# Two-layer transformer with attention, convolution, feed-forward and eight routed experts

A Trainium2 kernel in raw Bass, and a series of changes to it. Each change is traced through the code, then its result is given.

Weights stream as numbered units through a ring of six slots: SP loads `RAW`, ACT rounds it into `WH`, DVE puts the remainder into `WL`, and PE multiplies with both parts. The semaphores `raw_ready`, `rounded`, `split` and `unit_used` order these steps by absolute counts. Activations take a similar path: PE transposes into PSUM, ACT scales into `TMP`, and DVE splits into `HTH` and `HTL`, counted by `te_t`, `te_a`, `te_h` and `te_l`. After two layers a loop over eight experts reads each row count, picks a width with `by_width`, gathers rows in blocks of 128 by matmul with `SEL`, and stores the expert's rows to `ybuf`. Many SBUF tiles share addresses in turn, such as `MACC` and `OA`.

## The inputs

The reference program's inputs, by name, type and shape:

~~~text
x: float32 [1, 512, 1024]
c: float32 [1, 1024]
w_mod: float32 [2, 1024, 6144]
b_mod: float32 [2, 6144]
w_in: float32 [2, 1024, 2470]
b_fgate: float32 [2, 6]
w_conv: float32 [2, 3, 256]
q_norm_g: float32 [2, 256]
kv_norm_g: float32 [2, 256]
w_uq: float32 [2, 256, 576]
w_ukv: float32 [2, 256, 768]
head_norm_g: float32 [2, 1024]
w_o: float32 [2, 1024, 1024]
ln1_g: float32 [2, 1024]
ln1_b: float32 [2, 1024]
ln2_g: float32 [2, 1024]
ln2_b: float32 [2, 1024]
ffn_w_gate: float32 [1, 1024, 2816]
ffn_w_up: float32 [1, 1024, 2816]
ffn_w_down: float32 [1, 2816, 1024]
router_w: float32 [1, 1024, 8]
exp_w_gate: float32 [1, 8, 1024, 3584]
exp_w_up: float32 [1, 8, 1024, 3584]
exp_w_down: float32 [1, 8, 3584, 1024]
~~~

## The kernel

This version passes the check below. Parts that the changes do not touch are left out, as marked.

~~~python
import concourse.bass as bass
from concourse import mybir
from contextlib import ExitStack
P = 128
T, D = 512, 1024
TC, DC = T // P, D // P
NL = 2
HEADS, HD = 6, 64
KQ_MLA = 96
ROPE = 32
IN_W = 2470
FF, FE, NE = 2816, 3584, 8
EPS_LN, EPS_RMS = 1e-5, 1e-6
ALPHA = (2 * NL) ** 0.25
BIG = 1e30
Z0 = 3 * HEADS * HD
ZF, ZB, ZC, ZH, ZQ, ZK, ZR_ = 0, 6, 262, 518, 774, 1030, 1286
ZW = IN_W - Z0
C_ID, C_ONE, C_TRI, C_STRI, C_MASK, C_COS, C_SIN, C_IOTA, C_REV, C_ROW, C_EPS = (
    0, 128, 256, 384, 512, 640, 704, 768, 1280, 1288, 1296)
C_W = 1300
RING = 6
UNIT = 1024
PER_LAYER = 20 + 4 + 8
FFN_G, EXP_G = FF // 256, FE // 256
BASE = [0, PER_LAYER + 6 * FFN_G]
SWI_BASE = [PER_LAYER, BASE[1] + PER_LAYER]
WIDTHS = [P, 192, 256, 320, 384, 448, 512]
O_CHUNKS = [slice(0, 2), slice(2, 6, 3), slice(6, 8), slice(3, 5)]
O_ORDER = [0, 1, 2, 5, 6, 7, 3, 4]
def program(nc, a, out, ybuf):
    fp32, f32r, i32, u32 = mybir.dt.float32, mybir.dt.float32r, mybir.dt.int32, mybir.dt.uint32
    ACT, ALU, AX = mybir.ActivationFunctionType, mybir.AluOpType, mybir.AxisListType
    ds = bass.ds
    MUL, ADD, SUB, MAX, MIN = ALU.mult, ALU.add, ALU.subtract, ALU.max, ALU.min
    ctx = ExitStack()
    with ctx:
# ... lines 38 to 48 left out
        def sem(name):
            if name not in sems:
                sems[name] = ctx.enter_context(nc.semaphore(name))
            return sems[name]
        X = at("X", [P, TC, D], fp32)
        XL = at("XL", [P, TC, D], f32r, start)
        HTH = at("HTH", [P, DC, T], f32r)
        hth_at = start + 16384
        HTL = at("HTL", [P, DC, T], f32r)
        htl_at = hth_at + 16384
        RAW = [at(f"RAW{i}", [P, UNIT], fp32) for i in range(RING)]
        WH = [at(f"WH{i}", [P, UNIT], f32r) for i in range(RING)]
        WL = [at(f"WL{i}", [P, UNIT], f32r) for i in range(RING)]
        CST = at("CST", [P, C_W], fp32)
        TMP = at("TMP", [P, 2, T], fp32)
        xg_at = used[0]
        GB = at("GB", [P, 2, D], fp32)
        XG = at("XG", [P, D], fp32, xg_at)
        ident = CST[:, C_ID:C_ID + P]
        ones = CST[:, C_ONE:C_ONE + P]
        VROW = at("VROW", [32, P], fp32)
        CACT = at("CACT", [P, DC], fp32)
        VCOL = at("VCOL", [P, 24], fp32)
        MODC = at("MODC", [P, 2 * NL * 2, DC], fp32)
        BF = at("BF", [P, NL, HEADS], fp32)
        sel_at = used[0]
        FG = at("FG", [P, 4, TC * HEADS], fp32)
        SS = at("SS", [P, 2, 64], fp32)
        KRO = at("KRO", [P, TC, ROPE], fp32)
        RTK = at("RTK", [P, 4, 64], fp32)
        SEL = at("SEL", [P, TC, P], f32r, sel_at)
        assert used[0] - sel_at >= 4 * TC * P
        NM = at("NM", [P, 2, TC], fp32)
        RSUM = at("RSUM", [P, 2, TC], fp32)
        RD = at("RD", [P, 2, TC], fp32)
        BNS = at("BNS", [P, 2, 12], fp32)
        MV = at("MV", [P, 2, 2], fp32)
        LNS = at("LNS", [P, 2, 2], fp32)
        RW = at("RW", [P, DC, NE], fp32)
        RWH = at("RWH", [P, DC, NE], f32r)
        RWL = at("RWL", [P, DC, NE], f32r)
        RT8 = at("RT8", [P, 10, TC * NE], fp32)
        RT1 = at("RT1", [P, 8, TC], fp32)
        PLACE = at("PLACE", [P, TC, NE + 1], fp32)
        CNT = at("CNT", [P, NE], i32)
        ROWI = at("ROWI", [P, 2, TC], u32)
        ZERO = at("ZERO", [P, 512], f32r)
        arena = used[0]
        QA = at("QA", [P, HEADS, TC, KQ_MLA], fp32)
        KA = at("KA", [P, HEADS, TC, KQ_MLA], fp32)
        VA = at("VA", [P, HEADS, TC, HD], fp32)
        zr_at = used[0]
        ZR = at("ZR", [P, TC, ZW], fp32)
        oa_at = used[0]
        OA = at("OA", [P, TC, 16, HD], fp32)
        assert used[0] <= nc.sbuf_usable_end, (used[0], nc.sbuf_usable_end)
        MACC = [at(f"MACC{i}", [P, D], fp32, oa_at + 4096 * i) for i in range(2)]
        MODW = [at(f"MODW{i}", [P, D], fp32, oa_at + 4096 * (2 + i)) for i in range(2)]
        CN = at("CN", [P, TC, 512], fp32, htl_at + 8192)
        U1 = at("U1", [P, TC, 256], fp32, hth_at + 8192)
        U2 = at("U2", [P, TC, 256], fp32, hth_at + 12288)
        QT = [at(f"QT{i}", [P, T], fp32, hth_at + 8192 + 2048 * i) for i in range(2)]
        KT = [at(f"KT{i}", [P, T], fp32, hth_at + 12288 + 2048 * i) for i in range(2)]
        SQ = [at(f"SQ{i}", [P, TC, KQ_MLA], fp32, zr_at + 3072 * i) for i in range(2)]
        SK = [at(f"SK{i}", [P, TC, KQ_MLA], fp32, zr_at + 3072 * i + 1536) for i in range(2)]
        PR = [at(f"PR{i}", [P, T], fp32, zr_at + 6144 + 2048 * i) for i in range(2)]
        PTS = [at(f"PTS{i}", [P, T], fp32, zr_at + 10240 + 2048 * i) for i in range(2)]
        RTMP = at("RTMP", [P, 4, HEADS * TC * 16], fp32, zr_at + 14336)
        WCV = at("WCV", [P, 3, 256], fp32, oa_at + 8192)
        OSQ = at("OSQ", [P, TC, D], fp32, arena)
        ACC = at("ACC", [P, DC, T], fp32, arena)
        HAH = at("HAH", [P, 2, T], f32r, arena + 16384)
        HAL = at("HAL", [P, 2, T], f32r, arena + 20480)
        SIL = at("SIL", [P, 2, T], fp32, arena + 24576)
        LT = [at(f"LT{i}", [P, D], fp32, arena + 16384 + 4096 * i) for i in range(2)]
        LNR = at("LNR", [P, 2, D], fp32, arena + 24576)
        YT = at("YT", [P, TC, D], fp32, arena + 28672)
        XH = at("XH", [P, TC, D], f32r, arena + 45056)
        YG = [[at(f"YG{i}{j}", [P, D], fp32, arena + 8192 * i + 4096 * j) for j in range(2)] for i in range(2)]
        assert arena + 45056 + 16384 <= nc.sbuf_usable_end
        PS = ctx.enter_context(nc.psum_tensor("PS", [P, 8, 512], fp32))
# ... lines 130 to 142 left out
        def load(eng, c, d6, src, k, n):
            if c >= RING:
                eng.wait_ge(split, c - RING + 1 + RING * d6)
            dst = RAW[c % RING][:, 0:k * n].rearrange("p (k n) -> p k n", k=k)
            eng.dma_start(dst, src).then_inc(raw_ready[c % RING], 16)
        def round_unit(eng, c, d6, n=UNIT):
            s = c % RING
            eng.wait_ge(raw_ready[s], 16 * (c // RING + 1 + d6))
            if c >= RING:
                eng.wait_ge(unit_used, c - RING + 1 + RING * d6)
            eng.activation(WH[s][:, 0:n], RAW[s][:, 0:n], ACT.Copy).then_inc(rounded, 1)
        def rest_unit(eng, c, d6, n=UNIT):
            s = c % RING
            eng.wait_ge(rounded, c + 1 + RING * d6)
            eng.tensor_tensor(WL[s][:, 0:n], RAW[s][:, 0:n], WH[s][:, 0:n].bitcast(fp32), SUB).then_inc(split, 1)
        def win_cols(c):
            return min(512, IN_W - 512 * c)
        UP_COLS = [480, 96, 512, 256]
        def unit_cols(l, n):
            if n < 20:
                return 2 * win_cols(n // 4)
            return 2 * UP_COLS[n - 20] if n < 24 else UNIT
        te_t, te_a, te_h, te_l = sem("te_transposed"), sem("te_scaled"), sem("te_rounded"), sem("te_split")
        TE = {}
# ... lines 167 to 169 left out
        TE_X = 28 * NL
        def te_scale(eng, m, md, bank, n, scale, bias=0.0):
            eng.wait_ge(te_t, m + 1 + md)
            if m >= 2:
                eng.wait_ge(te_l, m - 1 + md)
            eng.activation(TMP[:, m % 2, 0:n], PS[:, bank, 0:n], ACT.Identity, bias=bias, scale=scale).then_inc(te_a, 1)
        def te_split(eng, m, md, k, n):
            eng.wait_ge(te_a, m + 1 + md)
            eng.tensor_copy(HTH[:, k, 0:n], TMP[:, m % 2, 0:n]).then_inc(te_h, 1)
            eng.wait_ge(te_h, m + 1 + md)
            eng.tensor_tensor(HTL[:, k, 0:n], TMP[:, m % 2, 0:n], HTH[:, k, 0:n].bitcast(fp32), SUB).then_inc(te_l, 1)
        def te_transposes(eng, m, bank, srcs):
            for i, s in enumerate(srcs):
                ins = eng.transpose(PS[:, bank, i * P:(i + 1) * P], s, ident)
            ins.then_inc(te_t, 1)
        sel_done, gathered, xg_a, xg_v = (sem(s) for s in ("selected", "rows_gathered", "rows_out_act", "rows_out_dve"))
        def block_select(eng, e, j):
            eng.wait_ge(gathered, 4 * e + j)
            for i in range(TC):
                ins = eng.tensor_scalar(SEL[:, i, :], CST[:, C_IOTA + j * P:C_IOTA + (j + 1) * P],
                                        PLACE[:, i, ds(e, 1)], None, ALU.is_equal)
            ins.then_inc(sel_done, 1)
        def block_gather(eng, e, j, bank):
            eng.wait_ge(sel_done, 4 * e + j + 1)
            for h in range(2):
                for i in range(TC):
                    for z, xt in enumerate((XH, XL)):
                        ins = eng.matmul(PS[:, bank + h, :], SEL[:, i, :], xt[:, i, h * 512:(h + 1) * 512],
                                         start=(i == 0 and z == 0), stop=(i == TC - 1 and z == 1))
            ins.then_inc(gathered, 1)
        def block_rows(eng, e, j, bank, h):
            eng.wait_ge(gathered, 4 * e + j + 1)
            eng.wait_ge(te_t, TE_X + 2 * (4 * e + j))
            dst, src = XG[:, h * 512:(h + 1) * 512], PS[:, bank + h, :]
            (eng.copy(dst, src) if h == 0 else eng.tensor_copy(dst, src)).then_inc(xg_v if h else xg_a, 1)
        def block_turn(eng, e, j, bank):
            for h, done in enumerate((xg_a, xg_v)):
                eng.wait_ge(done, 4 * e + j + 1)
                for k in range(4):
                    ins = eng.transpose(PS[:, bank + h, k * P:(k + 1) * P], XG[:, (4 * h + k) * P:(4 * h + k + 1) * P], ident)
                ins.then_inc(te_t, 1)
        def block_scale(eng, e, j, bank):
            for h in range(2):
                m = TE_X + 2 * (4 * e + j) + h
                eng.wait_ge(te_t, m + 1)
                eng.wait_ge(te_l, m - 1)
                for k in range(4):
                    ins = eng.activation(TMP[:, h, k * P:(k + 1) * P], PS[:, bank + h, k * P:(k + 1) * P], ACT.Identity,
                                         bias=shift_col(1, 1, 4 * h + k), scale=scale_col(1, 1, 4 * h + k))
                ins.then_inc(te_a, 1)
        def block_split(eng, e, j):
            for h in range(2):
                m = TE_X + 2 * (4 * e + j) + h
                hi, lo = (z[:, 4 * h:4 * h + 4, j * P:(j + 1) * P] for z in (HTH, HTL))
                t = TMP[:, h, :].rearrange("p (k n) -> p k n", n=P)
                eng.wait_ge(te_a, m + 1)
                eng.tensor_copy(hi, t).then_inc(te_h, 1)
                eng.wait_ge(te_h, m + 1)
                eng.tensor_tensor(lo, t, hi.bitcast(fp32), SUB).then_inc(te_l, 1)
        def no_blocks(eng, e, blocks, *counts):
            if blocks < 4:
                for s, base, k in counts:
                    eng.wait_ge(s, base + k * (4 * e + blocks))
                    eng.sem_inc(s, k * (4 - blocks))
        modw_ready = [sem("modw_ready0"), sem("modw_ready1")]
        modw_used, macc_init, macc_zero = sem("modw_used"), sem("macc_init"), sem("macc_zero")
        mod_red, mod_out = sem("mod_reduced"), sem("mod_out")
        MOD_WHEN = {(0, 0): [2], (0, 1): [3], (0, 2): [4], (0, 3): [5], (0, 4): [6, 7],
                    (1, 0): [8], (1, 1): [9], (1, 2): [10], (1, 3): [11], (1, 4): []}
        def mod_bank(c, j):
            return ((c + 1) % 2) * 4 + (2 if c < 4 else j * 2)
# ... lines 241 to 261 left out
        def mod_reduce(eng, q, bank):
            eng.wait_ge(modw_used, 8 * (q + 1))
            if q % 3 == 2:
                for h in range(2):
                    ins = eng.matmul(PS[:, bank + h, :], ones, MACC[q % 2][:, h * 512:(h + 1) * 512],
                                     start=True, stop=True)
            else:
                for j in range(DC):
                    ins = eng.matmul(PS[:, bank, j:j + 1], MACC[q % 2][:, j * P:(j + 1) * P], ones[:, 0:1],
                                     start=True, stop=True)
            ins.then_inc(mod_red, 1)
# ... lines 273 to 281 left out
        def shift_col(l, j, k):
            return MODC[:, 4 * l + 2 * j, k:k + 1]
        def scale_col(l, j, k):
            return MODC[:, 4 * l + 2 * j + 1, k:k + 1]
# ... lines 286 to 293 left out
        A = {s: sem("att_" + s) for s in ("staged", "tq", "tk", "qev", "kev", "score", "mask", "max", "exp", "tp", "pev", "pv", "rd", "oev")}
# ... lines 295 to 299 left out
        def ATT(l, g):
            return HEADS * (2 * l + g)
        def stage_head(eng, hb, h, p, K, wait):
            if wait:
                eng.wait_ge(A["tk"], hb - 1)
            eng.tensor_copy(SQ[p][:, :, 0:K], QA[:, ds(h, 1), :, 0:K])
            eng.tensor_copy(SK[p][:, :, 0:K], KA[:, ds(h, 1), :, 0:K]).then_inc(A["staged"], 1)
# ... lines 307 to 313 left out
        def att_tk(eng, hb, p, K):
            eng.wait_ge(A["qev"], hb + 1)
            for i in range(TC):
                ins = eng.transpose(PS[0:K, 6, i * P:(i + 1) * P], SK[p][:, i, 0:K], ident)
            ins.then_inc(A["tk"], 1)
# ... lines 319 to 341 left out
        def att_pe(eng, l, g):
            K, b = (HD + 2, KQ_MLA)[g], ATT(l, g)
            def head(hb, h, p, last=False, first=False):
                w = not (first and b == 0)
                att_tp(eng, hb, 0, w)
                if not last:
                    att_tq(eng, hb + 1, 1 - p, K)
                att_tp(eng, hb, 1, w)
                att_pv(eng, hb, h, 0, p, w)
                if not last:
                    att_tk(eng, hb + 1, 1 - p, K)
                att_tp(eng, hb, 2)
                att_pv(eng, hb, h, 1, p, w)
                if not last:
                    att_score(eng, hb + 1, 0, 1 - p, K)
                    att_score(eng, hb + 1, 1, 1 - p, K)
                att_tp(eng, hb, 3)
                att_pv(eng, hb, h, 2, p, w)
                if not last:
                    att_score(eng, hb + 1, 2, 1 - p, K)
                    att_score(eng, hb + 1, 3, 1 - p, K)
                att_pv(eng, hb, h, 3, p, w)
            if g == 0:
                eng.wait_ge(gate_q, 2 * (l + 1))
                eng.wait_ge(te_l, TE["c", l] + 4)
            else:
                eng.wait_ge(up_out, 16 * (l + 1))
            att_tq(eng, b, 0, K, first=True)
            att_tk(eng, b, 0, K)
            for i in range(TC):
                att_score(eng, b, i, 0, K, first=(b == 0))
            head(b, 0, 0, first=True)
            with eng.Fori(0, 2) as it:
                head(b + 1 + 2 * it, 1 + 2 * it, 1)
                head(b + 2 + 2 * it, 2 + 2 * it, 0)
            head(b + 5, 5, 1, last=True)
        def att_act(eng, l, g):
            K, b = (HD + 2, KQ_MLA)[g], ATT(l, g)
            def qev(hb, p):
                eng.wait_ge(A["tq"], hb + 1)
                eng.copy(QT[p][0:K, :], PS[0:K, 6, :]).then_inc(A["qev"], 1)
# ... lines 383 to 389 left out
            def pev(hb, i, wait=True):
                eng.wait_ge(A["tp"], 4 * hb + i + 1)
                if wait:
                    eng.wait_ge(A["pv"], 4 * hb + i - 1)
                n = (i + 1) * P
                eng.copy(PTS[i % 2][:, 0:n], PS[:, 4 + i % 2, 0:n]).then_inc(A["pev"], 1)
# ... lines 396 to 417 left out
            def kev(hb, p):
                eng.wait_ge(A["tk"], hb + 1)
                eng.tensor_copy(KT[p][0:K, :], PS[0:K, 6, :]).then_inc(A["kev"], 1)
            def soft(hb, i, p):
                eng.wait_ge(A["score"], 4 * hb + i + 1)
                diag = PS[:, i, i * P:(i + 1) * P]
                eng.tensor_tensor(diag, diag, CST[:, C_MASK:C_MASK + P], ADD).then_inc(A["mask"], 1)
                eng.wait_ge(A["mask"], 4 * hb + i + 1)
                eng.tensor_reduce(NM[:, p, i:i + 1], PS[:, i, 0:(i + 1) * P], AX.X, MAX, negate=True).then_inc(A["max"], 1)
# ... lines 427 to 507 left out
        def ln_rows(eng, n):
            l, w = divmod(n, 2)
            if w == 0:
                eng.wait_ge(A["oev"], ATT(l, 1) + HEADS)
            elif l == 0:
                eng.wait_ge(acc_done, 1)
            else:
                eng.wait_ge(y_st, CLEARED + 16 * NE)
            for j, name in enumerate((f"ln{w + 1}_g", f"ln{w + 1}_b")):
                eng.dma_start(LNR[:, j, :], a[name][l:l + 1, :].to_broadcast([P, D])).then_inc(lnr_load, 16)
        silu_done, hm_done, hh_done, hl_done = (sem(s) for s in ("silu", "h_product", "h_rounded", "h_split"))
        dpart, dtaken, acc_done = sem("down_part"), sem("down_taken"), sem("acc_done")
        y_t, y_out, y_st = sem("y_transposed"), sem("y_out"), sem("y_stored")
        CLEARED = 16 * 4
        zero_done = sem("zero_done")
        class Swi:
            def __init__(s, base, G, gb, x, e=0):
                s.base, s.G, s.gb, s.x, s.e = base, G, gb + G * e, x + e, e
            def unit(s, g, j):
                return s.base + 4 + j, s.G * s.e + g - 1
            def unit0(s, j):
                return s.base + j, s.G * s.e
            def last(s, j):
                return s.base + 4 + j, s.G * s.e + s.G - 1
        def used_at(c_d):
            c, d = c_d
            return c + 1 + RING * d
        def swi_pe(eng, sw, N, next_block=lambda sw: None):
            small = N <= 256
            xh, xl = HTH, HTL
            def gate_up(g, units, first):
                for w in range(2):
                    for half in range(2):
                        c, d = units(2 * w + half)
                        if half == 0 and not first:
                            eng.wait_ge(hm_done if w else silu_done, sw.gb + g)
                        eng.wait_ge(split, used_at((c, d)))
                        s = c % RING
# ... lines 546 to 589 left out
        def swi_act(eng, sw, N, next_block=lambda sw: None):
            def rounded_h(g):
                eng.wait_ge(hm_done, sw.gb + g + 1)
                eng.activation(HAH[:, :, 0:N], SIL[:, :, 0:N], ACT.Copy).then_inc(hh_done, 1)
            def body(g, first):
                for j in range(2):
                    round_unit(eng, *sw.unit(g, j))
                silu0(g - 1, first)
                for j in range(2, 4):
                    round_unit(eng, *sw.unit(g, j))
                if not first:
                    eng.wait_ge(unit_used, used_at(sw.unit(g - 1, 5)))
                rounded_h(g - 1)
                for j in range(4, 6):
                    round_unit(eng, *sw.unit(g, j))
            def silu0(g, first):
                if first:
                    eng.wait_ge(unit_used, used_at(sw.unit0(1)))
                else:
                    eng.wait_ge(hl_done, sw.gb + g)
                    eng.wait_ge(unit_used, used_at(sw.unit(g, 1)))
                eng.activation(SIL[:, :, 0:N], PS[:, 0:2, 0:N], ACT.Silu).then_inc(silu_done, 1)
            for j in range(4):
                round_unit(eng, *sw.unit0(j))
            body(1, True)
            with eng.Fori(2, sw.G) as g:
                body(g, False)
            silu0(sw.G - 1, False)
            eng.wait_ge(unit_used, used_at(sw.unit(sw.G - 1, 5)))
            rounded_h(sw.G - 1)
            for j in range(2):
                round_unit(eng, *sw.last(j))
            next_block(sw)
        def swi_dve(eng, sw, N, next_select=lambda sw: None, next_block=lambda sw: None):
            small = N <= 256
            def product(g):
                eng.wait_ge(silu_done, sw.gb + g + 1)
                up = PS[:, 2:4, 0:N]
                eng.tensor_tensor(SIL[:, :, 0:N], SIL[:, :, 0:N], up, MUL).then_inc(hm_done, 1)
            def low_h(g):
                eng.wait_ge(hh_done, sw.gb + g + 1)
                eng.tensor_tensor(HAL[:, :, 0:N], SIL[:, :, 0:N], HAH[:, :, 0:N].bitcast(fp32), SUB).then_inc(hl_done, 1)
            def take_down(g, units):
                for dc in range(DC):
                    eng.wait_ge(dpart, DC * (sw.gb + g) + dc + 1)
                    eng.tensor_tensor(ACC[:, dc, 0:N], ACC[:, dc, 0:N], PS[:, 4 + dc % 4, 0:N], ADD).then_inc(dtaken, 1)
            def body(g, first):
                for j in range(4):
                    rest_unit(eng, *sw.unit(g, j))
                if not first and not small:
                    take_down(g - 2, None)
                eng.wait_ge(unit_used, used_at(sw.unit0(3) if first else sw.unit(g - 1, 3)))
                product(g - 1)
                for j in range(4, 6):
                    rest_unit(eng, *sw.unit(g, j))
                low_h(g - 1)
            if not small:
                eng.memset(ACC[:, :, 0:N], 0.0).then_inc(dve_acc, 1)
                eng.wait_ge(dve_acc, sw.x + 1)
            for j in range(4):
                rest_unit(eng, *sw.unit0(j))
            body(1, True)
            with eng.Fori(2, sw.G) as g:
                body(g, False)
            if not small:
                take_down(sw.G - 2, None)
            next_select(sw)
            eng.wait_ge(unit_used, used_at(sw.unit(sw.G - 1, 3)))
            product(sw.G - 1)
            for j in range(2):
                rest_unit(eng, *sw.last(j))
            low_h(sw.G - 1)
            next_block(sw)
            if small:
                eng.wait_ge(unit_used, used_at(sw.last(1)))
                for b in range(4):
                    ins = eng.tensor_copy(ACC[:, 2 * b:2 * b + 2, 0:N],
                                          PS[:, 4 + b, :].rearrange("p (a n) -> p a n", a=2)[:, :, 0:N])
                ins.then_inc(dtaken, DC * sw.G)
            else:
                take_down(sw.G - 1, None)
            if small:
                eng.sem_inc(dve_acc, 1)
            eng.wait_ge(dtaken, DC * (sw.gb + sw.G + 1))
            eng.sem_inc(acc_done, 1)
        dve_acc, ht_done = sem("acc_cleared"), sem("h_transposed")
# ... lines 676 to 689 left out
            def turn(g):
                eng.wait_ge(hm_done, sw.gb + g + 1)
                for fc in range(2):
                    ins = eng.transpose(PS[:, 1, fc * P:(fc + 1) * P], SIL[:, 0, fc * P:(fc + 1) * P], ident)
                ins.then_inc(ht_done, 1)
# ... lines 695 to 720 left out
        def narrow_act(eng, sw):
            def silu(g, gate):
                eng.wait_ge(unit_used, gate)
                eng.activation(SIL[:, 0, 0:256], PS[:, 0, 0:256], ACT.Silu).then_inc(silu_done, 1)
            def rounded_h(g):
                eng.wait_ge(ht_done, sw.e * sw.G + g + 1)
                eng.activation(HAH[:, :, 0:P], PS[:, 1, 0:256].rearrange("p (f n) -> p f n", n=P), ACT.Copy).then_inc(hh_done, 1)
            def body(g, first):
                for j in range(2):
                    round_unit(eng, *sw.unit(g, j))
                if not first:
                    eng.wait_ge(hl_done, sw.gb + g - 1)
                silu(g - 1, used_at(sw.unit0(1) if first else sw.unit(g - 1, 1)))
                for j in range(2, 4):
                    round_unit(eng, *sw.unit(g, j))
                if not first:
                    eng.wait_ge(unit_used, used_at(sw.unit(g - 1, 5)))
                rounded_h(g - 1)
                for j in range(4, 6):
                    round_unit(eng, *sw.unit(g, j))
            for j in range(4):
                round_unit(eng, *sw.unit0(j))
            body(1, True)
            with eng.Fori(2, sw.G) as g:
                body(g, False)
            eng.wait_ge(hl_done, sw.gb + sw.G - 1)
            silu(sw.G - 1, used_at(sw.unit(sw.G - 1, 1)))
            block_rows(eng, sw.e + 1, 0, 6, 0)
            eng.wait_ge(unit_used, used_at(sw.unit(sw.G - 1, 5)))
            rounded_h(sw.G - 1)
            for j in range(2):
                round_unit(eng, *sw.last(j))
            block_scale(eng, sw.e + 1, 0, 6)
        def narrow_dve(eng, sw):
            def product(g, up):
                eng.wait_ge(silu_done, sw.gb + g + 1)
                eng.wait_ge(unit_used, up)
                eng.tensor_tensor(SIL[:, 0, 0:256], SIL[:, 0, 0:256], PS[:, 2, 0:256], MUL).then_inc(hm_done, 1)
            def low_h(g):
                eng.wait_ge(hh_done, sw.gb + g + 1)
                eng.tensor_tensor(HAL[:, :, 0:P], PS[:, 1, 0:256].rearrange("p (f n) -> p f n", n=P),
                                  HAH[:, :, 0:P].bitcast(fp32), SUB).then_inc(hl_done, 1)
            def body(g, first):
                for j in range(2):
                    rest_unit(eng, *sw.unit(g, j))
                product(g - 1, used_at(sw.unit0(3) if first else sw.unit(g - 1, 3)))
                for j in range(2, 4):
                    rest_unit(eng, *sw.unit(g, j))
                low_h(g - 1)
                for j in range(4, 6):
                    rest_unit(eng, *sw.unit(g, j))
            for j in range(4):
                rest_unit(eng, *sw.unit0(j))
            body(1, True)
            with eng.Fori(2, sw.G) as g:
                body(g, False)
            block_select(eng, sw.e + 1, 0)
            product(sw.G - 1, used_at(sw.unit(sw.G - 1, 3)))
            block_rows(eng, sw.e + 1, 0, 6, 1)
            low_h(sw.G - 1)
            for j in range(2):
                rest_unit(eng, *sw.last(j))
            block_split(eng, sw.e + 1, 0)
            eng.sem_inc(dve_acc, 1)
            eng.sem_inc(dtaken, DC * sw.G)
            eng.sem_inc(acc_done, 1)
# ... lines 787 to 789 left out
            def gu(units, g):
                for w in range(2):
                    for half in range(2):
                        load(eng, *units(2 * w + half), up[w][:, ds(e * DC + 4 * half, 4), ds(g * 256, 256)], 4, 256)
            def dn_(units, g):
                for fc in range(2):
                    load(eng, *units(4 + fc), dn[:, ds(e * 2 * sw.G + 2 * g + fc, 1), :], 1, D)
# ... lines 797 to 801 left out
        def by_width(eng, count, body, widths=WIDTHS):
            if len(widths) == 1:
                body(widths[0])
                return
            with eng.If(count <= widths[0]):
                body(widths[0])
            with eng.Else():
                by_width(eng, count, body, widths[1:])
        routed = sem("routed")
        def expert(eng, engine_body):
            with eng.Fori(0, NE) as e:
                count = eng.value_load(CNT[0:1, ds(e, 1)], min_val=0, max_val=T)
                sw = Swi(SWI_BASE[1], EXP_G, FFN_G, 1, e)
                by_width(eng, count, lambda N: engine_body(sw, e, N))
        block = ctx.enter_context(nc.Block())
        @block.sync
        def _(sp):
            sp.dma_start(CST[:, :], a["consts"]).then_inc(loads, 16)
            sp.dma_start(VROW[0:8, :], a["c"].rearrange("b (k p) -> (b k) p", p=P)).then_inc(loads, 16)
# ... lines 821 to 824 left out
            for l in range(NL):
                sp.dma_start(BF[:, l, :], a["b_fgate"][l:l + 1, :].to_broadcast([P, HEADS])).then_inc(loads, 16)
            sp.dma_start(RW[:, :, :], a["router_w"][0].rearrange("(k p) e -> p k e", p=P)).then_inc(loads, 16)
            sp.wait_ge(modw_used, 12)
# ... lines 829 to 857 left out
            def link(ins):
                step[0] += 1
                ins.then_inc(pool_step, 1)
                pool.wait_ge(pool_step, step[0])
# ... lines 862 to 886 left out
                def tap(k):
                    return WCV[:, k:k + 1, :].to_broadcast([P, TC, 256])
# ... lines 889 to 915 left out
        def _(act):
# ... lines 917 to 919 left out
            for l in range(NL):
# ... lines 921 to 933 left out
                        def heads(s, lo, hi):
                            return s[:, lo:hi].rearrange("p (h d) -> p h d", d=HD)
# ... lines 936 to 991 left out
                att_act(act, l, 1)
                act.wait_ge(A["oev"], ATT(l, 1) + HEADS)
                act.wait_ge(conv_done, l + 1)
                for i in range(TC):
# ... lines 996 to 1003 left out
                    round_unit(act, b + n, 0)
                ln_act(act, 2 * l)
                for k in range(DC):
                    te_scale(act, TE["h2", l] + k, 0, k, T, scale_col(l, 1, k), shift_col(l, 1, k))
                if l == 0:
                    swi_act(act, Swi(SWI_BASE[0], FFN_G, 0, 0), T)
            act.activation(RWH[:, :, :], RW[:, :, :], ACT.Copy).then_inc(sem("router_rounded"), 1)
            act.wait_ge(sem("route_diff"), 1)
            act.activation(RT1[:, 5, :], RT1[:, 4, :], ACT.Exp).then_inc(sem("route_exp"), 1)
            act.wait_ge(routed, 2)
            act.wait_ge(y_st, CLEARED)
            block_rows(act, 0, 0, 6, 0)
            block_scale(act, 0, 0, 6)
            def next_block(sw):
                block_rows(act, sw.e + 1, 0, 0, 0)
                block_scale(act, sw.e + 1, 0, 0)
            def body(sw, e, N):
                blocks = (N + P - 1) // P
                for j in range(1, blocks):
                    block_rows(act, e, j, 2, 0)
                    block_scale(act, e, j, 2)
                no_blocks(act, e, blocks, (xg_a, 0, 1), (te_a, TE_X, 2))
                if N == P:
                    narrow_act(act, sw)
                else:
                    swi_act(act, sw, N, next_block)
                for sb in range(blocks):
                    if N == P:
                        act.wait_ge(unit_used, used_at(sw.last(1)))
                    else:
                        act.wait_ge(y_t, 4 * e + sb + 1)
                    if sb == 0:
                        act.wait_ge(y_st, CLEARED + 16 * e)
                    ins = act.copy(YT[:, sb, 0:512], PS[:, 4 + sb % 2 * 2, :])
                    ins.then_inc(y_out, 1 if sb < blocks - 1 else 5 - blocks)
                act.wait_ge(sem("y_out_dve"), 4 * e + 8)
                act.wait_ge(y_out, 4 * e + 8)
                yv = ybuf.rearrange("(b p) d -> p b d", p=P)
                act.dma_start(yv[:, ds(4 * e, blocks), :], YT[:, 0:blocks, :]).then_inc(y_st, 16)
            expert(act, body)
            ln_act(act, 3)
            act.wait_ge(y_st, CLEARED + 16 * NE)
        @block.vector
        def _(dv):
            def link(ins):
                steps["dve"] += 1
                ins.then_inc(dve, 1)
                dv.wait_ge(dve, steps["dve"])
# ... lines 1052 to 1058 left out
            for l in range(NL):
# ... lines 1060 to 1117 left out
                dv.wait_ge(A["staged"], ATT(l, 1))
                dv.tensor_copy(KA[:, :, :, 64:96], KRO[:, :, :].unsqueeze(1).to_broadcast([P, HEADS, TC, ROPE])).then_inc(rope_done, 1)
                for n in range(24, 30):
                    rest_unit(dv, b + n, 0)
# ... lines 1122 to 1135 left out
                    rest_unit(dv, b + n, 0)
                ln_dve(dv, 2 * l, lambda i: PS[:, i::4, :], lambda i: dv.wait_ge(unit_used, b + PER_LAYER))
                for k in range(DC):
                    te_split(dv, TE["h2", l] + k, 0, k, T)
                if l == 0:
                    swi_dve(dv, Swi(SWI_BASE[0], FFN_G, 0, 0), T)
            dv.wait_ge(sem("router_rounded"), 1)
            dv.tensor_tensor(RWL[:, :, :], RW[:, :, :], RWH[:, :, :].bitcast(fp32), SUB).then_inc(sem("router_split"), 1)
            v8 = [RT8[:, j, :].rearrange("p (i e) -> p i e", e=NE) for j in range(10)]
            v1 = [RT1[:, j, :] for j in range(8)]
            def b1(j):
                return RT1[:, j, :].unsqueeze(2).to_broadcast([P, TC, NE])
            rev = CST[:, C_REV:C_REV + NE].unsqueeze(1).to_broadcast([P, TC, NE])
# ... lines 1149 to 1174 left out
                link(dv.tensor_tensor(RT8[:, 8, :], RT8[:, 6, :], RT8[:, 3 + c, :], MUL))
                link(dv.tensor_reduce(v1[2], v8[8], AX.X, ADD))
                link(dv.tensor_copy(ROWI[:, c, :], v1[2]))
            link(dv.tensor_copy(XH[:, :, :], X[:, :, :]))
            link(dv.tensor_tensor(XL[:, :, :], X[:, :, :], XH[:, :, :].bitcast(fp32), SUB))
            dv.sem_inc(routed, 1)
            block_select(dv, 0, 0)
            block_rows(dv, 0, 0, 6, 1)
            block_split(dv, 0, 0)
            def next_block(sw):
                block_rows(dv, sw.e + 1, 0, 0, 1)
                block_split(dv, sw.e + 1, 0)
            def body(sw, e, N):
                blocks = (N + P - 1) // P
                for j in range(1, blocks):
                    block_select(dv, e, j)
                    block_rows(dv, e, j, 2, 1)
                    block_split(dv, e, j)
                no_blocks(dv, e, blocks, (sel_done, 0, 1), (xg_v, 0, 1), (te_h, TE_X, 2), (te_l, TE_X, 2))
                if N == P:
                    narrow_dve(dv, sw)
                else:
                    swi_dve(dv, sw, N, lambda sw: block_select(dv, sw.e + 1, 0), next_block)
                for sb in range(blocks):
                    if N == P:
                        dv.wait_ge(unit_used, used_at(sw.last(1)))
                    else:
                        dv.wait_ge(y_t, 4 * e + sb + 1)
                    if sb == 0:
                        dv.wait_ge(y_st, CLEARED + 16 * e)
                    ins = dv.tensor_copy(YT[:, sb, 512:1024], PS[:, 5 + sb % 2 * 2, :])
                    ins.then_inc(sem("y_out_dve"), 1 if sb < blocks - 1 else 5 - blocks)
            dv.memset(ACC[:, :, :], 0.0).then_inc(sem("y_out_dve"), 4)
            dv.wait_ge(sem("y_out_dve"), 4)
# ... lines 1209 to 1218 left out
        def _(pe):
            pe.wait_ge(loads, 16 * 9)
            pe.transpose(PS[:, 0, 0:32], VROW[:, :], CST[0:32, C_ID:C_ID + 32]).then_inc(vrow_t, 1)
            mod_reduce(pe, 0, 4)
            mod_reduce(pe, 1, 6)
            pe.wait_ge(mod_out, 2)
            for l in range(NL):
                b = BASE[l]
                if l:
                    pe.wait_ge(acc_done, 1)
                    for i in range(TC):
                        for k in range(DC):
                            ins = pe.transpose(PS[:, 2 * i + k // 4, k % 4 * P:(k % 4 + 1) * P],
                                               ACC[:, k, i * P:(i + 1) * P], ident)
                        ins.then_inc(sem("ffn_t"), 1)
                    pe.wait_ge(ln_x, 8)
                for k in range(DC):
                    te_transposes(pe, TE["h1", l] + k, k, [X[:, i, k * P:(k + 1) * P] for i in range(TC)])
                pe.wait_ge(te_l, TE["h1", l] + 8)
                for c in range(5):
                    n = win_cols(c)
                    for u in range(4):
                        pe.wait_ge(split, b + 4 * c + u + 1)
                        s = (b + 4 * c + u) % RING
                        for i in range(TC):
                            if u == 0 and c >= 2:
                                pe.wait_ge(z_out, 20 * l + 4 * (c - 2) + i + 1)
                            if u == 0 and i == 2 and c:
                                pe.wait_ge(mod_out, MOD_WHEN[l, c - 1][-1] + 1)
                            for kk in range(2):
                                k = 2 * u + kk
# ... lines 1250 to 1252 left out
                                                    start=(k == 0 and j == 0), stop=(k == DC - 1 and j == 2))
                        ins.then_inc(unit_used, 1)
                    for j, q in enumerate(MOD_WHEN[l, c]):
                        if c:
                            pe.wait_ge(z_out, 20 * l + 4 * c)
                        mod_reduce(pe, q, mod_bank(c, j))
                pe.wait_ge(z_out, 20 * (l + 1))
                if l == 0:
                    pe.wait_ge(mod_out, 8)
                pe.wait_ge(gate_f, l + 1)
                for i in range(TC):
                    for j in range(i + 1):
                        w = CST[:, C_TRI:C_TRI + P] if j == i else ones
                        ins = pe.matmul(PS[:, 0, i * HEADS:(i + 1) * HEADS], w, FG[:, 3, j * HEADS:(j + 1) * HEADS],
                                        start=(j == 0), stop=(j == i))
                ins.then_inc(gate_s, 1)
                pe.wait_ge(kr_done, 2 * (l + 1))
                for k in range(4):
                    te_transposes(pe, TE["c", l] + k, 4 + k, [CN[:, i, k * P:(k + 1) * P] for i in range(TC)])
                att_pe(pe, l, 0)
                pe.wait_ge(A["oev"], ATT(l, 1))
                for j in range(4):
                    n = UP_COLS[j]
                    s = (b + 20 + j) % RING
# ... lines 1277 to 1287 left out
                att_pe(pe, l, 1)
                pe.wait_ge(A["oev"], ATT(l, 1) + HEADS)
                pe.wait_ge(on_done, 4 * (l + 1))
                for k in range(DC):
                    te_transposes(pe, TE["o", l] + k, k,
                                  [OA[:, i, 2 * k:2 * k + 2, :].rearrange("p h d -> p (h d)") for i in range(TC)])
                pe.wait_ge(te_l, TE["o", l] + 8)
                for half in range(2):
                    for u in range(4):
# ... lines 1297 to 1330 left out
            def next_block(sw):
                pe.wait_ge(hm_done, sw.gb + sw.G)
                block_gather(pe, sw.e + 1, 0, 0)
                block_turn(pe, sw.e + 1, 0, 0)
            def body(sw, e, N):
                blocks = (N + P - 1) // P
                for j in range(1, blocks):
                    if j > 1:
                        pe.wait_ge(te_a, TE_X + 2 * (4 * e + j))
                    block_gather(pe, e, j, 2)
                    block_turn(pe, e, j, 2)
                no_blocks(pe, e, blocks, (gathered, 0, 1), (te_t, TE_X, 2))
                if N > P:
                    pe.sem_inc(ht_done, EXP_G)
                pe.wait_ge(y_out, 4 * e + 4)
                pe.wait_ge(sem("y_out_dve"), 4 * e + 4)
                pe.wait_ge(te_l, TE_X + 8 * e + 8)
                if N == P:
                    narrow_pe(pe, sw)
                    return
                swi_pe(pe, sw, N, next_block)
                pe.wait_ge(acc_done, e + 2)
                for sb in range(blocks):
                    if sb >= 2:
                        pe.wait_ge(y_out, 4 * e + sb + 3)
                        pe.wait_ge(sem("y_out_dve"), 4 * e + sb + 3)
                    for k in range(DC):
                        ins = pe.transpose(PS[:, 4 + sb % 2 * 2 + k // 4, k % 4 * P:(k % 4 + 1) * P],
                                           ACC[:, k, sb * P:(sb + 1) * P], ident)
                    ins.then_inc(y_t, 1 if sb < blocks - 1 else 5 - blocks)
            expert(pe, body)
_NAMES = ['x', 'c', 'w_mod', 'b_mod', 'w_in', 'b_fgate', 'w_conv', 'q_norm_g', 'kv_norm_g', 'w_uq', 'w_ukv',
# ... lines 1363 to 1383 left out
def kernel(**inputs):
# ... lines 1385 to 1390 left out
    for name in _NAMES + ["consts"]:
        v = np.ascontiguousarray(inputs[name]) if name != "consts" else constants()
        arrays["in_" + name] = v
        aps[name] = nc.dram_tensor("in_" + name, v.shape, mb.dt.from_np(v.dtype), kind="ExternalInput").ap()
    out = nc.dram_tensor("out", (1, T, D), mb.dt.float32, kind="ExternalOutput").ap()
    ybuf = nc.dram_tensor("expert_rows", (NE * T, D), mb.dt.float32, kind="Internal").ap()
# ... lines 1397 to 1399 left out
~~~

## The check

Each version is built for the chip and then run in the instruction-level simulator with its race detector on. The run must end, and the outputs must be finite and agree with the reference within bounds. A version can fail by a data race (a PSUM bank conflict among them), a semaphore race, a deadlock, NaN or inf, wrong values, a read of memory that it has not written, or a refusal by the build. The simulator fills memory that was never written with NaN and refuses most reads of bytes that still belong to an earlier tile.

## Change 1, to the kernel above

~~~diff
--- before.py
+++ after.py
@@ -150,7 +150,7 @@
             eng.wait_ge(raw_ready[s], 16 * (c // RING + 1 + d6))
             if c >= RING:
                 eng.wait_ge(unit_used, c - RING + 1 + RING * d6)
-            eng.activation(WH[s][:, 0:n], RAW[s][:, 0:n], ACT.Copy).then_inc(rounded, 1)
+            eng.copy(WH[s][:, 0:n], RAW[s][:, 0:n]).then_inc(rounded, 1)
         def rest_unit(eng, c, d6, n=UNIT):
             s = c % RING
             eng.wait_ge(rounded, c + 1 + RING * d6)
@@ -183,8 +183,9 @@
                 ins = eng.transpose(PS[:, bank, i * P:(i + 1) * P], s, ident)
             ins.then_inc(te_t, 1)
         sel_done, gathered, xg_a, xg_v = (sem(s) for s in ("selected", "rows_gathered", "rows_out_act", "rows_out_dve"))
-        def block_select(eng, e, j):
-            eng.wait_ge(gathered, 4 * e + j)
+        def block_select(eng, e, j, first=False):
+            if not first:
+                eng.wait_ge(gathered, 4 * e + j)
             for i in range(TC):
                 ins = eng.tensor_scalar(SEL[:, i, :], CST[:, C_IOTA + j * P:C_IOTA + (j + 1) * P],
                                         PLACE[:, i, ds(e, 1)], None, ALU.is_equal)
@@ -521,8 +522,8 @@
         CLEARED = 16 * 4
         zero_done = sem("zero_done")
         class Swi:
-            def __init__(s, base, G, gb, x, e=0):
-                s.base, s.G, s.gb, s.x, s.e = base, G, gb + G * e, x + e, e
+            def __init__(s, base, G, gb, x, e=0, ahead=0):
+                s.base, s.G, s.gb, s.x, s.e, s.ahead = base, G, gb + G * e, x + e, e, ahead
             def unit(s, g, j):
                 return s.base + 4 + j, s.G * s.e + g - 1
             def unit0(s, j):
@@ -609,7 +610,7 @@
                     eng.wait_ge(hl_done, sw.gb + g)
                     eng.wait_ge(unit_used, used_at(sw.unit(g, 1)))
                 eng.activation(SIL[:, :, 0:N], PS[:, 0:2, 0:N], ACT.Silu).then_inc(silu_done, 1)
-            for j in range(4):
+            for j in range(sw.ahead, 4):
                 round_unit(eng, *sw.unit0(j))
             body(1, True)
             with eng.Fori(2, sw.G) as g:
@@ -646,7 +647,7 @@
             if not small:
                 eng.memset(ACC[:, :, 0:N], 0.0).then_inc(dve_acc, 1)
                 eng.wait_ge(dve_acc, sw.x + 1)
-            for j in range(4):
+            for j in range(sw.ahead, 4):
                 rest_unit(eng, *sw.unit0(j))
             body(1, True)
             with eng.Fori(2, sw.G) as g:
@@ -738,7 +739,7 @@
                 rounded_h(g - 1)
                 for j in range(4, 6):
                     round_unit(eng, *sw.unit(g, j))
-            for j in range(4):
+            for j in range(sw.ahead, 4):
                 round_unit(eng, *sw.unit0(j))
             body(1, True)
             with eng.Fori(2, sw.G) as g:
@@ -769,7 +770,7 @@
                 low_h(g - 1)
                 for j in range(4, 6):
                     rest_unit(eng, *sw.unit(g, j))
-            for j in range(4):
+            for j in range(sw.ahead, 4):
                 rest_unit(eng, *sw.unit0(j))
             body(1, True)
             with eng.Fori(2, sw.G) as g:
@@ -808,10 +809,15 @@
             with eng.Else():
                 by_width(eng, count, body, widths[1:])
         routed = sem("routed")
+        AHEAD = 2
+        def units_ahead(eng, e, part):
+            with eng.If(e < NE - 1):
+                for j in range(AHEAD):
+                    part(eng, SWI_BASE[1] + j, EXP_G * (e + 1))
         def expert(eng, engine_body):
             with eng.Fori(0, NE) as e:
                 count = eng.value_load(CNT[0:1, ds(e, 1)], min_val=0, max_val=T)
-                sw = Swi(SWI_BASE[1], EXP_G, FFN_G, 1, e)
+                sw = Swi(SWI_BASE[1], EXP_G, FFN_G, 1, e, AHEAD)
                 by_width(eng, count, lambda N: engine_body(sw, e, N))
         block = ctx.enter_context(nc.Block())
         @block.sync
@@ -1007,6 +1013,9 @@
                     te_scale(act, TE["h2", l] + k, 0, k, T, scale_col(l, 1, k), shift_col(l, 1, k))
                 if l == 0:
                     swi_act(act, Swi(SWI_BASE[0], FFN_G, 0, 0), T)
+                else:
+                    for j in range(AHEAD):
+                        round_unit(act, SWI_BASE[1] + j, 0)
             act.activation(RWH[:, :, :], RW[:, :, :], ACT.Copy).then_inc(sem("router_rounded"), 1)
             act.wait_ge(sem("route_diff"), 1)
             act.activation(RT1[:, 5, :], RT1[:, 4, :], ACT.Exp).then_inc(sem("route_exp"), 1)
@@ -1027,6 +1036,7 @@
                     narrow_act(act, sw)
                 else:
                     swi_act(act, sw, N, next_block)
+                units_ahead(act, e, round_unit)
                 for sb in range(blocks):
                     if N == P:
                         act.wait_ge(unit_used, used_at(sw.last(1)))
@@ -1139,6 +1149,9 @@
                     te_split(dv, TE["h2", l] + k, 0, k, T)
                 if l == 0:
                     swi_dve(dv, Swi(SWI_BASE[0], FFN_G, 0, 0), T)
+                else:
+                    for j in range(AHEAD):
+                        rest_unit(dv, SWI_BASE[1] + j, 0)
             dv.wait_ge(sem("router_rounded"), 1)
             dv.tensor_tensor(RWL[:, :, :], RW[:, :, :], RWH[:, :, :].bitcast(fp32), SUB).then_inc(sem("router_split"), 1)
             v8 = [RT8[:, j, :].rearrange("p (i e) -> p i e", e=NE) for j in range(10)]
@@ -1178,7 +1191,7 @@
             link(dv.tensor_copy(XH[:, :, :], X[:, :, :]))
             link(dv.tensor_tensor(XL[:, :, :], X[:, :, :], XH[:, :, :].bitcast(fp32), SUB))
             dv.sem_inc(routed, 1)
-            block_select(dv, 0, 0)
+            block_select(dv, 0, 0, True)
             block_rows(dv, 0, 0, 6, 1)
             block_split(dv, 0, 0)
             def next_block(sw):
@@ -1195,6 +1208,7 @@
                     narrow_dve(dv, sw)
                 else:
                     swi_dve(dv, sw, N, lambda sw: block_select(dv, sw.e + 1, 0), next_block)
+                units_ahead(dv, e, rest_unit)
                 for sb in range(blocks):
                     if N == P:
                         dv.wait_ge(unit_used, used_at(sw.last(1)))
~~~

The change makes `round_unit` use `copy`, lets `block_select` skip its first wait, and has ACT and DVE round and split each expert's first `AHEAD` units before that expert's loop body begins. Two things are to be checked: whether each expert unit raises `rounded` and `split` exactly once, and whether the `RAW`, `WH` and `WL` slots that `units_ahead` touches are loaded and released when it needs them.

`SWI_BASE[1]` is 130 and an expert has 6 × 14 = 84 units, so unit u of expert e is number 130 + 84e + u. `units_ahead` passes `SWI_BASE[1] + j, EXP_G * (e + 1)`, which names units 0 and 1 of expert e + 1. The new `else` takes 130 and 131 for expert 0, and `e < NE - 1` skips the call in expert 7. All four `unit0` loops start at `sw.ahead`, 2 for experts and 0 for layer 0. On ACT and DVE each number therefore comes once, in order.

Let n be unit 0 of expert e + 1, in slot 4. `load` waits for `split` at n - 5, which DVE reaches inside `body(13, False)`. `round_unit` waits for that load on `raw_ready[4]` and for `unit_used` at n - 5. `swi_act` and `narrow_act` have both already waited for `used_at(sw.unit(sw.G - 1, 5))`, which is n - 2, and unit 1 needs only n - 4. `rest_unit` follows `rounded`, so `WL` is free too.

`copy` stays a plain ScalarE copy, and the skipped wait was for 0.

Verdict: it passes the check.

Result: the version passed the check.

## Change 2, to the kernel above

~~~diff
--- before.py
+++ after.py
@@ -226,11 +226,10 @@
                 eng.tensor_copy(hi, t).then_inc(te_h, 1)
                 eng.wait_ge(te_h, m + 1)
                 eng.tensor_tensor(lo, t, hi.bitcast(fp32), SUB).then_inc(te_l, 1)
-        def no_blocks(eng, e, blocks, *counts):
-            if blocks < 4:
-                for s, base, k in counts:
-                    eng.wait_ge(s, base + k * (4 * e + blocks))
-                    eng.sem_inc(s, k * (4 - blocks))
+        def no_blocks(eng, n, *sems_steps):
+            if n:
+                for s, k in sems_steps:
+                    eng.sem_inc(s, k * n)
         modw_ready = [sem("modw_ready0"), sem("modw_ready1")]
         modw_used, macc_init, macc_zero = sem("modw_used"), sem("macc_init"), sem("macc_zero")
         mod_red, mod_out = sem("mod_reduced"), sem("mod_out")
@@ -1022,7 +1021,7 @@
                 for j in range(1, blocks):
                     block_rows(act, e, j, 2, 0)
                     block_scale(act, e, j, 2)
-                no_blocks(act, e, blocks, (xg_a, 0, 1), (te_a, TE_X, 2))
+                no_blocks(act, 4 - blocks, (xg_a, 1), (te_a, 2))
                 if N == P:
                     narrow_act(act, sw)
                 else:
@@ -1190,7 +1189,7 @@
                     block_select(dv, e, j)
                     block_rows(dv, e, j, 2, 1)
                     block_split(dv, e, j)
-                no_blocks(dv, e, blocks, (sel_done, 0, 1), (xg_v, 0, 1), (te_h, TE_X, 2), (te_l, TE_X, 2))
+                no_blocks(dv, 4 - blocks, (sel_done, 1), (xg_v, 1), (te_h, 2), (te_l, 2))
                 if N == P:
                     narrow_dve(dv, sw)
                 else:
@@ -1339,7 +1338,7 @@
                         pe.wait_ge(te_a, TE_X + 2 * (4 * e + j))
                     block_gather(pe, e, j, 2)
                     block_turn(pe, e, j, 2)
-                no_blocks(pe, e, blocks, (gathered, 0, 1), (te_t, TE_X, 2))
+                no_blocks(pe, 4 - blocks, (gathered, 1), (te_t, 2))
                 if N > P:
                     pe.sem_inc(ht_done, EXP_G)
                 pe.wait_ge(y_out, 4 * e + 4)
~~~

The change rewrites `no_blocks` so that each engine adds the counts of absent blocks at once, without first waiting for the counts of the blocks present. Two things are to be checked: whether `te_t` and `te_a` reach the values awaited in `block_scale` and `block_split` only after the matching writes finish, and whether `te_l` reaches `TE_X + 8 * e + 8` only once `HTH` and `HTL` are complete.

`TE_X` is 56. For expert 0, block 0, `block_turn` raises `te_t` to 57 and 58, each on the last transpose of a half, and `block_scale(act, 0, 0, 6)` waits for 57 before it reads PSUM. With a count up to 128, `blocks` is 1, the loop over `j` is empty, and `no_blocks(pe, 4 - blocks, (gathered, 1), (te_t, 2))` adds 6. The Trainium skill's PSUM page says semaphore ops run on the sequencer, which waits for earlier instructions to be dispatched, not completed. The 6 can land on 56 and give 62 with neither half written, so ACT's wait passes too early. With two or three blocks, 4 or 2 is added directly behind a `block_turn`.

ACT's addition to `te_a` has the same fault against `block_split`, but ACT reaches it only after its own waits on `te_t`.

For `te_l`, PE wants 64: two per block present and two per absent block make 8 above 56, so every increment is needed and that place holds. The race on `te_t` decides.

Verdict: it fails with a semaphore race.

Result: the version failed with a semaphore race.

~~~text
SemaphoreRace: PE (I-12465) increments semaphore 109:te_transposed from 58 to 64 and is not ordered after Activation (I-2353)'s wait for it >= 57, which can be met by PE (I-12438) (incremented it to 57) and also by this update: on hardware the wait may pass after either.
~~~

## Change 3, on top of change 1

~~~diff
--- before.py
+++ after.py
@@ -1191,7 +1191,7 @@
             link(dv.tensor_copy(XH[:, :, :], X[:, :, :]))
             link(dv.tensor_tensor(XL[:, :, :], X[:, :, :], XH[:, :, :].bitcast(fp32), SUB))
             dv.sem_inc(routed, 1)
-            block_select(dv, 0, 0, True)
+            block_select(dv, 0, 0)
             block_rows(dv, 0, 0, 6, 1)
             block_split(dv, 0, 0)
             def next_block(sw):
@@ -1208,7 +1208,6 @@
                     narrow_dve(dv, sw)
                 else:
                     swi_dve(dv, sw, N, lambda sw: block_select(dv, sw.e + 1, 0), next_block)
-                units_ahead(dv, e, rest_unit)
                 for sb in range(blocks):
                     if N == P:
                         dv.wait_ge(unit_used, used_at(sw.last(1)))
~~~

The change restores the wait on `gathered` in the first `block_select` call and removes DVE's `units_ahead` call from the expert body, leaving ACT's in place. Two things are to be checked: whether the wait on `gathered` for expert 0, block 0 can be met when DVE reaches it, and whether the first `AHEAD` units of every expert are written to `WL` and counted in `split`.

`block_select(dv, 0, 0)` waits for `gathered` at 4 * 0 + 0 = 0, which holds from the start.

The removed call raised `split` for units 0 and 1 of experts 1 to 7. `range(sw.ahead, 4)` still starts at 2, and ACT's call still raises `rounded`. Expert 0 ends with `split` at 130 + 84 = 214. Expert 1 owns units 214 to 297, but DVE adds only 82, up to 296. `WL[4]` and `WL[5]` also keep older remainders, a fault of values that only a finished run would show.

PE's gate is absolute: `eng.wait_ge(split, used_at((c, d)))` asks n + 1. On the 128-wide path DVE, with `split` at 294, waits in `block_rows(eng, sw.e + 1, 0, 6, 1)` for PE to bring `gathered` to 9, ahead of its last two units. PE needs 295 for unit 294. If PE's gather stands behind that unit, the circle closes there. If it stands in front, or on a wider path, DVE brings `split` to 296 at most, while unit 296 needs 297. DVE's further increments lie behind `unit_used` at 298 or `y_t` at 5, both PE's.

Verdict: it deadlocks.

Result: the version deadlocked.

~~~text
DeadlockException: Deadlock detected!
simulate(): machine quiescent with 17 timeline(s) still parked — deadlock:
  Core 0: PE waits for DVE, DVE waits for PE.
  The program has branches, so an instruction said to be still to come may never run.
  Core 0: PE is stuck at I-12723 (Matmult, kernel.py:703): split (Sem107) is 294 and must be >= 295. DVE I-6323 (TensorTensor, kernel.py:157) adds 1 on each pass of its loop, and DVE is stuck in that loop at I-16296; 111 more instructions would add to it.
  Core 0: DVE is stuck at I-16296 (FusedRegOps, just before kernel.py:205): rows_gathered (Sem114) is 8 and must be >= 9. PE I-12551 (EventSemaphore, just after kernel.py:819) adds 3 on each pass of its loop, and PE is stuck in that loop at I-12723; 23 more instructions would add to it.
  Core 0: ACT is stuck at I-16136 (FusedRegOps
~~~
